# Two-layer mixer and gated feed-forward network with streamed, split weights

A Trainium2 kernel in raw Bass, and a series of changes to it. Each change is traced through the code, then its result is given.

The kernel passes 210 weight slabs of 128 by 1024 values through two buffers, `raw[0]` and `raw[1]`, which the sync queue fills by DMA. The gpsimd engine splits each slab into `w_hi[p]` and `w_lo[p]`, adding two to `split` per slab, and the tensor engine multiplies with both halves, into the two PSUM tensors `pair` for all but the `dft` slabs. A slab load waits until the slab two places before it has been split, and a split waits on `done` until the tensor engine has finished with the buffers it overwrites. Beside the slabs, the sync queue loads 80 rows of `mods` into the two `mod_slot` buffers; the vector engine reduces each row against `c_b` and adds one to `mod_used`. The scalar and vector engines evacuate `pair`, run norms, retention, gating and residuals, and order themselves by per-layer semaphores.

## The inputs

The reference program's inputs, by name, type and shape:

~~~text
x: float32 [1, 512, 1024]
c: float32 [1, 1024]
ctx: float32 [1, 256, 1024]
c_ctx: float32 [1024]
w_mod: float32 [2, 1024, 6144]
b_mod: float32 [2, 6144]
w_in: float32 [2, 1024, 3072]
ret_decay_logit: float32 [2, 2, 8]
mix_conv_w: float32 [2, 3, 256]
w_out: float32 [2, 1024, 1024]
ffn_w_up: float32 [2, 1024, 5632]
ffn_conv_w: float32 [2, 3, 5632]
ffn_w_down: float32 [2, 2816, 1024]
final_norm_g: float32 [1024]
~~~

## The kernel

This version passes the check below. Parts that the changes do not touch are left out, as marked.

~~~python
import concourse.bass as bass
from concourse import mybir
from concourse.alu_op_type import AluOpType as ALU
import numpy as np
P = 128
T, C = 512, 256
TC = T + C
D = 1024
KB = D // P
DEPTH = 2
H, HD = 8, 64
HB = H * HD // P
CH = 128
NLC, NCC = T // CH, C // CH
FB = 256 // P
FG = 64
HID = 2816
NHB = HID // P
GROUPS = [8, 7, 7]
EPS = 1e-6
GRID_W = 64
ROPE_BASE = 10000.0
SH1, SC1, G1, SH2, SC2, G2 = range(6)
Y_ORDER = [6, 7, 0, 1, 2, 3, 4, 5]
def dft_slabs(layer):
    return NLC + (NCC if layer == 0 else 0)
def stream_plan():
    at, plan = 0, {}
    for l in range(DEPTH):
        for name, n in (("kv", 2 * HB), ("q", HB), ("cch", 2 * FB), ("cbf", 2 * FB), ("g", HB),
                        ("dft", dft_slabs(l)), ("out", KB)):
            plan[l, name] = at
            at += n
        for g, n in enumerate(GROUPS):
            plan[l, "up", g] = at
            at += 2 * n
            plan[l, "down", g] = at
            at += KB
    plan["end"] = at
    return plan
PLAN = stream_plan()
def pair_uses(s):
    return (s - sum(dft_slabs(l) for l in range(DEPTH) if PLAN[l, "dft"] < s)) // 2
MOD_ORDER = ([(0, k, b) for k in (SC1, SH1, G1, SH2, SC2, G2) for b in range(KB)]
             + [(1, k, b) for k in (SC1, SH1, G1, SH2, SC2, G2) for b in range(KB)])
MOD_START = 2 * KB
MODS_KVQ = [3, 3, 4, 4, 2, 0]
MODS_LAST = 2
MODS_OUT = 2
MODS_UP = 2
MOD_KIND = [SC1, SH1, G1, SH2, SC2, G2]
def mod_col(l, kind, b=0):
    return (l * 6 + MOD_KIND.index(kind)) * KB + b
# ... lines 54 to 64 left out
            items.append(("state", 0, c, ("f", (c + 1) % 2), ("f", c % 2)))
    return items
def mixer_plan(l):
    steps = []
    for item in retention_plan(l):
        if item[0] == "state":
            steps.append(item)
        else:
            steps += [(name,) + item[1:] for name in ("scores", "out", "sums", "roots")]
    tiles = [("tile", phase, j, k) for phase, n in (("cch", 2 * FB), ("cbf", 2 * FB), ("g", HB))
             for j in range(n) for k in range(KB)]
    plan, used = [], 0
    for n, step in enumerate(steps):
        upto = len(tiles) * (n + 1) // len(steps)
        plan += tiles[used:upto] + [step]
        used = upto
    return plan
def build_program(nc, io):
    fp32, f32r = mybir.dt.float32, mybir.dt.float32r
    ACT = mybir.ActivationFunctionType
    top = [(nc.sbuf_base + 63) // 64 * 64]
    def at(name, shape, offset, dt=fp32):
        return nc.alloc_sbuf_tensor_at(name, shape, dt, offset=offset)
    def new(name, shape, dt=fp32):
        t = at(name, shape, top[0], dt)
        top[0] += (int(np.prod(shape[1:])) * 4 + 31) // 32 * 32
        return t
    x = new("x", [P, KB, TC])
    h_hi = new("h_hi", [P, KB, TC], f32r)
    h_lo = new("h_lo", [P, KB, TC], f32r)
    raw = [new(f"raw{i}", [P, 8 * P]) for i in range(2)]
    w_hi = [new(f"w_hi{i}", [P, 8 * P], f32r) for i in range(2)]
    w_lo = [new(f"w_lo{i}", [P, 8 * P], f32r) for i in range(2)]
    mask = new("mask", [P, 2, 4, CH])
    xi = new("xi", [P, 2, HB, CH])
    rope_cos = new("rope_cos", [P, T])
    rope_sin = new("rope_sin", [P, T])
    ident = new("ident", [P, P])
    chan = new("chan", [P, 2 * P])
    small = new("small", [P, 4])
    eps = new("eps", [P, 1])
    ones = new("ones", [P, 1])
    gate = new("gate", [P, 1])
    root_probe = new("root_probe", [P, 1])
    n_mod = len(MOD_ORDER)
    modv = new("modv", [P, 2, n_mod])
    mod_acc = new("mod_acc", [P, 2, 2])
    vec_w = {"bmod": n_mod, "ffnw": DEPTH * 2 * NHB * 3, "mixw": DEPTH * FB * 3, "fng": KB, "logit": DEPTH * 24}
    vec_at, n = {}, 0
    for k, v in vec_w.items():
        vec_at[k] = n
        n += v
    vecs = new("vecs", [P, n])
    ld = new("ld", [P, DEPTH * 24])
    ldt = new("ldt", [P, 3, DEPTH * 24])
    zeta = new("zeta", [P, 2, H])
    cdec = new("cdec", [P, 2, HB])
    c_cols = new("c_cols", [P, KB, 2])
    rs = new("rs", [P, 8])
    rinv = new("rinv", [P, 8])
    ct = new("ct", [P, TC])
    work = top[0]
    assert work + 92160 <= nc.sbuf_usable_end, (work + 92160, nc.sbuf_usable_end)
    Y = at("Y", [P, KB, TC], work)
    kT = at("kT", [P, HB, TC], work + 24576)
    ktok = at("ktok", [P, NLC + NCC, 4 * P], work + 36864)
    vtok = at("vtok", [P, NLC + NCC, 4 * P], work + 49152)
    z = at("z", [P, FB, TC], work + 61440)
    state = {"b": at("S_b", [P, NLC, HB, P], work + 67584), "f": at("S_f", [P, 2, HB, P], work + 75776)}
    St = at("St", [P, 2, 4, CH], work + 79872)
    osq = at("osq", [P, HB, CH], work + 86016)
    vz = at("vz", [P, H, HD], work + 83968)
    qxi = at("qxi", [P, 2, HB, CH], work + 88064)
    c_b = at("c_b", [P, 2, D], work + 67584)
    mod_slot = [at(f"mod_slot{i}", [P, D], work + 75776 + 4096 * i) for i in range(2)]
    rot = [at(f"rot{i}", [P, T], work + 83968 + 2048 * i) for i in range(2)]
    eb = at("eb", [P, 2, 4, CH], work + 88064)
    G_hi = at("G_hi", [P, NLC, 4 * P], work + 24576, f32r)
    G_lo = at("G_lo", [P, NLC, 4 * P], work + 32768, f32r)
    sg = [at(f"sg{i}", [P, TC], work + 61440 + 3072 * i) for i in range(2)]
    hid_hi = at("hid_hi", [P, max(GROUPS), TC], work, f32r)
    hid_lo = at("hid_lo", [P, max(GROUPS), TC], work + 24576, f32r)
    tv = at("tv", [P, TC], work + 49152)
    tg = at("tg", [P, TC], work + 52224)
    expo = at("expo", [P, 6, CH], work + 55296)
# ... lines 150 to 155 left out
    pair = [nc.alloc_psum_tensor(f"pair{i}", [P, 1024], fp32) for i in range(2)]
    aux01 = nc.alloc_psum_tensor("aux01", [P, 1024], fp32)
    aux23 = nc.alloc_psum_tensor("aux23", [P, 1024], fp32)
    def aux(i):
        return (aux01 if i < 2 else aux23)[:, (i % 2) * 512:(i % 2) * 512 + 512]
    def by_block(bank):
        return bank.rearrange("p (b i) -> p b i", b=HB)
    sem = nc.alloc_semaphore
    def vec(name, i):
        return vecs[:, vec_at[name] + i:vec_at[name] + i + 1]
    def vec_dyn(name, i):
        return vecs[:, bass.ds(i + vec_at[name], 1)]
    def mod(l, st, kind, b):
        i = mod_col(l, kind, b)
        return modv[:, st, i:i + 1]
    loaded = [sem(f"slab_loaded{i}") for i in range(2)]
    split = sem("slab_split")
    done = sem("slab_done")
    drained = [sem(f"pair_drained{i}") for i in range(2)]
    c_loaded, c_ready = sem("c_loaded"), sem("c_ready")
    x_loaded = [sem(f"x_loaded{i}") for i in range(4)]
    consts_loaded = sem("consts_loaded")
    c_cols_loaded, first_loaded = sem("c_cols_loaded"), sem("first_consts_loaded")
    start_loaded = [sem(f"start_mods_loaded{i}") for i in range(8)]
    start_used, start_rows_ready = sem("start_weights_used"), sem("start_rows_ready")
    start_turned, start_ready = sem("start_mods_turned"), sem("start_mods_ready")
    mod_loaded = [sem(f"mod_loaded{i}") for i in range(2)]
    mod_used, mods_ready = sem("mod_used"), sem("mods_ready")
    fills, gate_done = sem("fills_done"), sem("gate_done")
    out_ready, out_stored = sem("out_ready"), sem("out_stored")
    rot_loaded = [sem(f"rot_loaded{i}") for i in range(2)]
    ld_ready = sem("ld_ready")
    dve_chain = sem("dve_chain")
    S = []
    for l in range(DEPTH):
        names = ["decay_exp", "decay_ready", "roped", "tr_done", "v_moved", "k_moved", "conv_done", "vz_ready",
                 "u_done", "state_ready", "qxi_ready", "scores_done", "St_ready", "o_done", "o_copied", "osq_ready",
                 "hsum_done", "hrs_ready", "hrinv_ready", "hbc_done", "o_ready", "G_done", "G_hi_ready", "G_split",
                 "four_ready", "y_ready", "y_hi", "y_split", "tv_ready", "tg_ready", "silu_ready",
                 "p_ready", "hid_hi_ready", "hid_ready"] + (["x1_ctx", "x2_ctx"] if l == 0 else [])
        S.append({n: sem(f"{n}_{l}") for n in names})
    norms = {n: {k: sem(f"{k}_{n}") for k in ("sq_ready", "sq_added", "sums_done", "rs_ready", "rinv_ready", "rbc_ready",
                                             "nt_ready", "hi_ready", "h_ready")}
             for n in ("n1_0", "n2_0", "n1_1", "n2_1", "final")}
    def layer_cols(l):
        return [(0, 0, T), (1, T, TC)] if l == 0 else [(0, 0, T)]
    def drained_by(s):
        even = s - s % 2
        return drained[s % 2], pair_uses(even) + 1
    block = nc.Block()
    with block:
        @block.sync
        def _(sp):
            def load_slab(s, p):
                sp.dma_start(raw[p][:, :], io["slabs"][s, :, :]).then_inc(loaded[p], 16)
            def load_slabs(first, n):
                with sp.Fori(0, n) as i:
                    for p in range(2):
                        sp.wait_ge(split, 2 * (first + p - 1) + 4 * i)
                        load_slab(first + p + 2 * i, p)
            def load_mods(m, n):
                for j in range(m, m + n):
                    if j >= 2:
                        sp.wait_ge(mod_used, j - 1)
                    sp.dma_start(mod_slot[j % 2][:, :], io["mods"][j, :, :]).then_inc(mod_loaded[j % 2], 16)
            for i in range(KB):
                if i == 7:
                    sp.wait_ge(start_used, 1)
                sp.dma_start(start_slot[i % 7][:, :], io["start_mods"][i, :, :]).then_inc(start_loaded[i], 16)
                if 3 <= i < 7:
                    j = i - 3
                    sp.dma_start(x[:, 2 * j:2 * j + 2, :], io["x"][:, 2 * j:2 * j + 2, :]).then_inc(x_loaded[j], 16)
            load_slab(0, 0)
            load_slab(1, 1)
            tab = io["tables"]
            for dst, src in ((rope_cos[:, :], tab[:, 0:T]), (rope_sin[:, :], tab[:, T:2 * T]),
                             (expo[:, :, :].rearrange("p a b -> p (a b)"), tab[:, 2 * T:2 * T + 6 * CH]),
                             (chan[:, :], tab[:, 1920:2176])):
                sp.dma_start(dst, src).then_inc(consts_loaded, 16)
            s, m = 2, 0
            for n_mods in MODS_KVQ:
                load_slabs(s, 1)
                if s == 2:
                    sp.wait_ge(start_turned, 2)
                    for i, name in enumerate(("c", "c_ctx")):
                        sp.dma_start(c_b[:, i, :], io[name].to_broadcast([P, D])).then_inc(c_loaded, 16)
                load_mods(m, n_mods)
                s, m = s + 2, m + n_mods
            load_slabs(s, (PLAN[0, "out"] + 2 - s) // 2)
            sp.wait_ge(S[0]["o_ready"], NLC + NCC)
            for i in range(KB // 2):
                load_mods(m, MODS_OUT)
                m += MODS_OUT
                load_slabs(PLAN[0, "out"] + 2 + 2 * i, 1)
            for g, n in enumerate(GROUPS):
                s = PLAN[0, "up", g]
                if g == 2:
                    load_slabs(s, 1)
                with sp.Fori(0, n - 1) as i:
                    for p in range(2):
                        sp.wait_ge(split, 2 * (s + 1 + p) + 4 * i)
                        load_slab(s + 2 + p + 2 * i, p)
                        sp.wait_ge(mod_used, m + p - 1 + 2 * i)
                        sp.dma_start(mod_slot[p][:, :], io["mods"][2 * i + (m + p), :, :])\
                            .then_inc(mod_loaded[p], 16)
                m += (n - 1) * MODS_UP
                load_slabs(PLAN[0, "down", g], 1)
                load_mods(m, MODS_UP)
                m += MODS_UP
                if g:
                    load_slabs(PLAN[0, "down", g] + 2, KB // 2 - 1)
                    continue
                for i in range(KB // 2):
                    load_mods(m, MODS_OUT)
                    m += MODS_OUT
                    load_slabs(PLAN[0, "down", g] + 2 + 2 * i, 1)
            s = PLAN[1, "kv"]
            load_slabs(s, 1)
            for _ in range(2):
                s += 2
                load_slabs(s, 1)
                load_mods(m, MODS_LAST)
                m += MODS_LAST
            assert MOD_START + m == n_mod
            load_slabs(s + 2, (PLAN["end"] - s - 2) // 2)
            for k in range(KB):
                sp.wait_ge(out_ready, k + 1)
                sp.dma_start(io["out"][k, :, :], fin[:, k, :]).then_inc(out_stored, 16)
            sp.wait_ge(out_stored, 16 * KB)
        @block.gpsimd
        def _(pool):
            nc.gpsimd.memset(eps[:, :], EPS).then_inc(fills, 1)
            nc.gpsimd.memset(ones[:, :], 1.0).then_inc(fills, 1)
            pool.wait_ge(fills, 2)
            def split_slab(p, n, first):
                pool.wait_ge(loaded[p], 16 * (n + 1))
                if not first:
                    pool.wait_ge(done, 2 * n + (p - 1))
                nc.gpsimd.tensor_tensor(gate[:, 0:1], ones[:, 0:1], ones[:, 0:1], ALU.mult).then_inc(gate_done, 1)
                pool.wait_ge(gate_done, 1)
                nc.gpsimd.tensor_scalar(w_hi[p][:, :], raw[p][:, :], 1.0, 1.0, ALU.mult, ALU.mult).then_inc(split, 1)
                pool.wait_ge(split, 4 * n + (2 * p + 1))
                nc.gpsimd.tensor_tensor(w_lo[p][:, :], raw[p][:, :], w_hi[p][:, :].bitcast(fp32),
                                        ALU.subtract).then_inc(split, 1)
            for p in range(2):
                split_slab(p, 0, True)
            with pool.Fori(1, PLAN["end"] // 2) as i:
                for p in range(2):
                    split_slab(p, i, False)
        @block.scalar
        def _(act):
            tab = io["tables"]
            act.dma_start(c_cols[:, :, :], io["c_cols"]).then_inc(c_cols_loaded, 16)
            for dst, src in ((vecs[:, :], io["vecs"]), (ident[:, :], tab[:, 1792:1920]), (small[:, :], tab[:, 2176:2180])):
                act.dma_start(dst, src).then_inc(first_loaded, 16)
            act.wait_ge(c_cols_loaded, 16)
            nc.scalar.activation(c_cols[:, :, :], c_cols[:, :, :], ACT.Silu).then_inc(c_ready, 1)
            act.wait_ge(fills, 2)
            act.wait_ge(first_loaded, 16 * 3)
            act.wait_ge(ld_ready, 1)
            nc.scalar.activation(ldt[:, 0, :], ldt[:, 1, :], ACT.Exp, scale=-1.0).then_inc(ld_ready, 1)
            act.wait_ge(ld_ready, 3)
            def decays(l):
                s, o = S[l], l * 24
                if l:
                    act.wait_ge(S[0]["hid_ready"], NHB)
                act.wait_ge(consts_loaded, 16 * (4 + l))
                for d, dst in ((0, mask), (1, eb)):
                    for hh in range(H):
                        nc.scalar.activation(dst[:, hh % 2, hh // 2, :], expo[:, 2 * d, :], ACT.Exp,
                                             scale=ld[:, o + 8 * d + hh:o + 8 * d + hh + 1]).then_inc(s["decay_exp"], 1)
                for d in range(2):
                    for b in range(HB):
                        q = o + 16 + 4 * d + b
                        nc.scalar.activation(xi[:, d, b, :], expo[:, 4 + d, :], ACT.Exp, scale=ld[:, q:q + 1])\
                            .then_inc(s["decay_exp"], 1)
                    nc.scalar.activation(zeta[:, d, :], ld[:, o + 8 * d:o + 8 * d + 8], ACT.Exp,
                                         scale=small[:, 2 + d:3 + d]).then_inc(s["decay_exp"], 1)
                nc.scalar.activation(cdec[:, :, :].rearrange("p a b -> p (a b)"), ld[:, o + 16:o + 24], ACT.Exp,
                                     scale=float(CH)).then_inc(s["decay_exp"], 1)
            def norm(name, ncol, l, sh, x_ready):
                s = norms[name]
                for k in range(KB):
                    x_ready(k)
                    if k == 0:
                        nc.scalar.activation(root_probe[:, :], eps[:, :], ACT.Sqrt)
                    if k >= 3:
                        act.wait_ge(s["sq_added"], k - 2)
                    nc.scalar.activation((sq[k % 2] if k else sq_sum)[:, 0:ncol], x[:, k, 0:ncol], ACT.Square)\
                        .then_inc(s["sq_ready"], 1)
                act.wait_ge(s["sums_done"], 1)
# ... lines 347 to 359 left out
            def x_after(first_slab, ctx):
                def ready(k):
                    act.wait_ge(*drained_by(first_slab + k))
                    if ctx is not None:
                        act.wait_ge(ctx[0], ctx[1] + k + 1)
                return ready
            for l in range(DEPTH):
# ... lines 367 to 371 left out
                else:
                    norm("n1_1", TC, 1, SH1, x_after(PLAN[0, "down", 2], (S[0]["x2_ctx"], 2 * KB)))
                def copy_out(slab, dst, ncol):
                    p = slab % 2
                    act.wait_ge(done, slab + 1)
                    nc.scalar.activation(dst, pair[p][:, 0:ncol], ACT.Copy).then_inc(drained[p], 1)
                def swap(src, slab, unit):
                    p = unit % 2
                    act.wait_ge(*drained_by(slab))
                    if unit >= 2:
                        act.wait_ge(s["roped"], unit - 1)
                    for g in range(4):
                        a, b = 32 * g, 32 * (g ^ 1)
                        act.dma_start(rot[p][a:a + 32, :], src[b:b + 32]).then_inc(rot_loaded[p], 16)
                kv, q0 = PLAN[l, "kv"], PLAN[l, "q"]
                for j in range(HB):
                    copy_out(kv + 2 * j, kT[:, j, :], TC)
                    swap(kT[:, j, 0:T], kv + 2 * j, j)
                    copy_out(kv + 2 * j + 1, Y[:, j, :], TC)
                    if j == 0:
                        if l == 0:
# ... lines 393 to 398 left out
                for j in range(HB):
# ... lines 400 to 405 left out
                    swap(Y[:, j, 0:T], q0 + j, HB + j)
                def gate(j):
                    slab, p = PLAN[l, "g"] + j, j % 2
                    act.wait_ge(done, slab + 1)
                    if j >= 2:
                        act.wait_ge(s["y_ready"], j - 1)
                    nc.scalar.activation(sg[p][:, 0:nlat], pair[p][:, 0:nlat], ACT.Silu).then_inc(drained[p], 1)
                n = 0
                for step in mixer_plan(l):
                    if step[0] == "tile":
                        _, phase, j, k = step
                        if k < KB - 1:
                            continue
                        slab = PLAN[l, phase] + j
                        if phase == "cch" and j % 2 == 0:
# ... lines 421 to 423 left out
                        elif phase == "g" and j < 2:
                            act.wait_ge(s["conv_done"], FB)
                            gate(j)
                    elif step[0] == "out":
                        col = step[2]
# ... lines 429 to 437 left out
                if l == 0:
                    act.wait_ge(s["o_ready"], n)
                    for i, name in enumerate(("c", "c_ctx")):
                        act.dma_start(c_b[:, i, :], io[name].to_broadcast([P, D])).then_inc(c_loaded, 16)
                    act.dma_start(expo[:, :, :].rearrange("p a b -> p (a b)"), tab[:, 2 * T:2 * T + 6 * CH])\
                        .then_inc(consts_loaded, 16)
                def output_hi(k):
                    if k < HB:
                        act.wait_ge(s["y_ready"], k + 1)
                    elif k == 4:
                        act.wait_ge(s["four_ready"], FB * (2 if l == 0 else 1))
                    elif k == 6:
                        act.wait_ge(s["conv_done"], FB)
                        act.wait_ge(done, PLAN[l, "g"] + HB)
                    nc.scalar.activation(h_hi[:, k, 0:nlat], Y[:, k, 0:nlat], ACT.Copy).then_inc(s["y_hi"], 1)
                for n in range(dft_slabs(l)):
# ... lines 454 to 457 left out
                    if n < 2:
                        gate(2 + n)
                    elif n >= dft_slabs(l) - 2:
                        output_hi(Y_ORDER[n - dft_slabs(l) + 2])
# ... lines 462 to 467 left out
                u = 0
                for g, n in enumerate(GROUPS):
                    s0 = PLAN[l, "up", g]
                    def hidden(i, first):
                        act.wait_ge(done, s0 + 1 + 2 * i)
                        if not first:
                            act.wait_ge(s["hid_ready"], u + i)
                        w = (l * 2 * NHB + u) * 3 + 1 + 3 * i
# ... lines 476 to 485 left out
                    hidden(0, u == 0)
                    with act.Fori(1, n) as i:
                        hidden(i, False)
                    u += n
            norm("final", T, 0, None, x_after(PLAN[1, "down", 2], None))
        @block.vector
        def _(dve):
            steps = [0]
            def chain(ins, base=None):
                steps[0] += 1
                ins.then_inc(dve_chain, 1)
                dve.wait_ge(dve_chain, steps[0] if base is None else base + steps[0])
            def mod_dots(slab, col, acc, used):
                for st in range(2):
                    chain(nc.vector.tensor_tensor_reduce(out=aux01[:, :], in0=slab, in1=c_b[:, st, :], scale=1.0,
                                                         scalar=0.0, op0=ALU.mult, op1=ALU.add,
                                                         accum_out=mod_acc[:, acc, st:st + 1]), mod_dots.base)
                nc.vector.tensor_tensor(modv[:, :, bass.ds(col, 1)], mod_acc[:, acc, :].unsqueeze(2),
                                        vec_dyn("bmod", col).unsqueeze(1).to_broadcast([P, 2, 1]), ALU.add)\
                    .then_inc(used, 1)
            mod_dots.base = None
            def ring_mods(m, n):
                for j in range(m, m + n):
                    dve.wait_ge(mod_loaded[j % 2], 16 * (j // 2 + 1))
                    mod_dots(mod_slot[j % 2][:, :], MOD_START + j, j % 2, mod_used)
            def one_plus(l, kind, ready):
                c = mod_col(l, kind)
                nc.vector.tensor_scalar(modv[:, :, c:c + KB], modv[:, :, c:c + KB], 1.0, None, ALU.add).then_inc(ready, 1)
# ... lines 514 to 540 left out
            def add_square(name, ncol, p, k):
                s = norms[name]
                dve.wait_ge(s["sq_ready"], k + 1)
                if type(k) is not int or k > 1:
                    dve.wait_ge(s["sq_added"], k - 1)
                nc.vector.tensor_tensor(sq_sum[:, 0:ncol], sq_sum[:, 0:ncol], sq[p][:, 0:ncol], ALU.add)\
                    .then_inc(s["sq_added"], 1)
# ... lines 548 to 559 left out
                def first_mods(group, b0, n):
                    dve.wait_ge(start_turned, group + 1)
                    for i, one in ((b0, 1.0), (KB + b0, 0.0)):
                        nc.vector.scalar_tensor_tensor(
                            modv[:, :, i:i + n], aux(1 - group)[:, 2 * i:2 * i + 2 * n].rearrange("p (b s) -> p s b", s=2),
                            one, vecs[:, vec_at["bmod"] + i:vec_at["bmod"] + i + n].unsqueeze(1).to_broadcast([P, 2, n]),
                            ALU.add, ALU.add).then_inc(start_ready, 1)
                    dve.wait_ge(start_ready, 2 * group + 2)
                def scale(k):
                    if name == "n1_0" and k < 2:
                        first_mods(k, k, 1 if k == 0 else KB - 1)
                    for st, a, b in cols:
                        if k == 0:
                            dve.wait_ge(s["rbc_ready"], st + 1)
                        nc.vector.scalar_tensor_tensor(nt[k % 2][:, a:b], aux23[:, a:b], mod(l, st, sc, k),
                                                       x[:, k, a:b], ALU.mult, ALU.mult).then_inc(s["nt_ready"], 1)
# ... lines 576 to 591 left out
            def clear_states():
                for t in state.values():
                    chain(nc.vector.memset(t[:, :, :, :], 0.0))
            m = 0
            for l in range(DEPTH):
# ... lines 597 to 600 left out
                def rope(buf, unit):
                    p = unit % 2
                    dve.wait_ge(rot_loaded[p], 64 * (l * HB + unit // 2 + 1))
                    chain(nc.vector.tensor_tensor(rot[p][:, :], rot[p][:, :], rope_sin[:, :], ALU.mult))
                    chain(nc.vector.tensor_tensor(buf, buf, rope_cos[:, :], ALU.mult))
                    nc.vector.tensor_tensor(buf, buf, rot[p][:, :], ALU.add).then_inc(s["roped"], 1)
                for j in range(HB):
# ... lines 608 to 610 left out
                    if l == 0:
                        if j == 0:
                            dve.wait_ge(c_ready, 2)
                        ring_mods(m, MODS_KVQ[j])
                        m += MODS_KVQ[j]
                    elif j < 2:
                        ring_mods(m, MODS_LAST)
                        m += MODS_LAST
                    if j == 0:
                        decays(l)
# ... lines 621 to 623 left out
                for j in range(HB):
                    if l == 0 and j % 2:
                        ring_mods(m, MODS_KVQ[HB + j // 2])
                        m += MODS_KVQ[HB + j // 2]
                    if j < HB - 1:
                        rope(Y[:, j, 0:T], HB + j)
# ... lines 630 to 650 left out
                for item in mixer_plan(l):
                    if item[0] == "tile":
# ... lines 653 to 661 left out
                        if k == KB - 1 and phase == "g" and j == 0:
                            while conv_due:
                                convolution(conv_due.pop(0))
                        continue
                    if item[0] == "state":
                        _, d, c, prev, nxt = item
# ... lines 668 to 673 left out
                        for hh in range(2):
                            r = slice(HD * hh, HD * hh + HD)
                            U = by_block(aux(3))[r, :, r]
# ... lines 677 to 684 left out
                        dve.wait_ge(s["state_ready"], 2 * n_state)
                        continue
                    name, c, col, fwd, bwd = item
                    q = Y[:, 0:HB, col:col + CH]
# ... lines 689 to 710 left out
                def gated(j):
                    dve.wait_ge(*drained_by(PLAN[l, "g"] + j))
                    nc.vector.tensor_tensor(Y[:, j, 0:nlat], Y[:, j, 0:nlat], sg[j % 2][:, 0:nlat], ALU.mult)\
                        .then_inc(s["y_ready"], 1)
                def output_lo(n):
                    k = Y_ORDER[n]
                    dve.wait_ge(s["y_hi"], n + 1)
                    nc.vector.tensor_tensor(h_lo[:, k, 0:nlat], Y[:, k, 0:nlat], h_hi[:, k, 0:nlat].bitcast(fp32),
                                            ALU.subtract).then_inc(s["y_split"], 1)
# ... lines 720 to 736 left out
                for n in range(2, KB):
                    output_lo(n)
                def residual(first, kind, ctx_ready, ctx_before=0, mods=None, name=None):
                    start, per = steps[0], 0 if mods is None else 4
                    c0 = mod_col(l, kind)
                    for p in range(2):
                        dve.wait_ge(drained[p], pair_uses(first))
                    if ctx_before:
                        dve.wait_ge(ctx_ready, ctx_before)
                    def two_blocks(i):
                        for p in range(2):
                            if mods is not None:
                                mod_dots.base = per * i
                                dve.wait_ge(mod_loaded[p], 16 * (mods // 2 + 1) + 16 * i)
                                mod_dots(mod_slot[p][:, :], 2 * i + (MOD_START + mods + p), p, mod_used)
                                mod_dots.base = None
                            if name and type(i) is not int:
                                add_square(name, nlat, 1 - p, 2 * i + (p - 1))
                            dve.wait_ge(done, first + p + 1 + 2 * i)
                            for st, a0, a1 in reversed(cols):
                                nc.vector.scalar_tensor_tensor(
# ... lines 758 to 760 left out
                    if name:
                        two_blocks(0)
                        steps[0] = start
                    with dve.Fori(1 if name else 0, KB // 2) as i:
                        two_blocks(i)
                    steps[0] = start + per * (KB // 2)
# ... lines 767 to 775 left out
                u = 0
                for g, n in enumerate(GROUPS):
                    s0 = PLAN[l, "up", g]
                    per = 2 * (2 * len(cols) - 1) + (2 * MODS_UP if l == 0 else 0)
                    start = steps[0]
                    with dve.Fori(0, n) as i:
                        base = i * per
                        def outer_taps(t, p, w):
                            ops = []
                            for _, a0, a1 in cols:
                                ops += [(t[:, a0 + 1:a1], pair[p][:, a0:a1 - 1], 0),
                                        (t[:, a0:a1 - 1], pair[p][:, a0 + 1:a1], 2)]
                            for k, (dst, src, tap) in enumerate(ops):
                                ins = nc.vector.scalar_tensor_tensor(dst, src, vec_dyn("ffnw", w + tap), dst,
                                                                     ALU.mult, ALU.add)
# ... lines 791 to 795 left out
                        def block_mods(p):
                            if l == 0:
                                mod_dots.base = base
                                dve.wait_ge(mod_loaded[p], 16 * (m // 2 + 1) + 16 * i)
                                mod_dots(mod_slot[p][:, :], 2 * i + (MOD_START + m + p), p, mod_used)
                                mod_dots.base = None
# ... lines 802 to 817 left out
                    if l == 0:
                        m += MODS_UP * n
                    u += n
                    more = l == 0 and g == 0
                    residual(PLAN[l, "down", g], G2, s.get("x2_ctx"), g * KB if l == 0 else 0, m if more else None,
                             None if g < len(GROUPS) - 1 else "final" if l else "n1_1")
                    if more:
# ... lines 825 to 832 left out
        def _(pe):
            def products(out, cols, w, x_hi, x_lo, first, last, lo_ready):
                wh, wl = w
                for k, (wt, xt) in enumerate(((wh, x_hi), (wl, x_hi), (wh, x_lo))):
                    if k == 2 and lo_ready is not None:
                        pe.wait_ge(*lo_ready)
                    for a, b in cols:
                        ins = nc.tensor.matmul(out[:, a:b], wt, xt[:, a:b], start=first and k == 0, stop=last and k == 2)
                return ins
            def begin(p, s, uses):
                pe.wait_ge(split, 2 * s + 2)
                if uses is not None:
                    pe.wait_ge(drained[p], uses)
            def tile(p, n, order, hi, lo, cols, ready):
                k = order[n]
                hi_ready, lo_ready = ready(n) if ready is not None else (None, None)
                if hi_ready is not None:
                    pe.wait_ge(*hi_ready)
                t = slice(n * P, n * P + P) if order is not Y_ORDER else slice(k * P, k * P + P)
                ins = products(pair[p], cols, (w_hi[p][:, t], w_lo[p][:, t]), hi[:, k, :], lo[:, k, :],
                               n == 0, n == len(order) - 1, lo_ready)
                if n == len(order) - 1:
                    ins.then_inc(done, 1)
            def slab(p, s, uses, order, *rest):
                begin(p, s, uses)
                for n in range(len(order)):
                    tile(p, n, order, *rest)
            def in_turns(n, lag):
                return [(p, k - lag * p) for k in range(n + lag) for p in range(2) if 0 <= k - lag * p < n]
            def last_late(n, others):
                return ([(0, k) for k in range(n - 1)] + [(1, k) for k in range(others)] + [(0, n - 1)]
                        + [(1, k) for k in range(others, n)])
            def first_pair(first, order, hi, lo, cols, ready, turns):
                uses = pair_uses(first) or None
                for p, k in turns:
                    if k == 0:
                        begin(p, first + p, uses)
                    tile(p, k, order, hi, lo, cols, ready)
            def start_mods(k):
                pe.wait_ge(start_loaded[k], 16)
                for j in range(4):
                    ins = nc.tensor.matmul(pair[j // 2][0:2, j % 2 * 512:j % 2 * 512 + 512], c_cols[:, k, :],
                                           start_slot[k % 7][:, j * 512:j * 512 + 512], start=k == 0, stop=k == KB - 1)
                ins.then_inc(start_used, 1)
            def turn_mods():
                pe.wait_ge(start_rows_ready, 2)
                for bank, blocks in ((1, [0]), (0, range(1, KB))):
                    for i in [k + b for k in (0, KB) for b in blocks]:
                        ins = nc.tensor.matmul(aux(bank)[:, 2 * i:2 * i + 2], start_rows[0:2, i * P:i * P + P],
                                               ident[0:2, 0:2], start=True, stop=True)
                    ins.then_inc(start_turned, 1)
            def slabs(first, n, *rest):
                uses = pair_uses(first)
                with pe.Fori(0, n) as i:
                    for p in range(2):
                        slab(p, 2 * i + (first + p), i + uses, *rest)
            def sum_squares(name, ncol):
                s = norms[name]
                for part, (buf, wait) in enumerate(((sq_sum, (s["sq_added"], KB - 2)), (sq[1], (s["sq_ready"], KB)))):
                    pe.wait_ge(*wait)
                    for c in range(ncol // P):
                        ins = nc.tensor.matmul(aux(2)[:, c:c + 1], buf[:, c * P:c * P + P], ones[:, 0:1],
                                               start=part == 0 and c == 0, stop=True, skip_group_check=True)
                ins.then_inc(s["sums_done"], 1)
            def slabs_into_norm(first, order, hi, lo, cols, ready, name, free):
                ncol = cols[-1][1]
                rest = (order, hi, lo, cols, ready)
                first_pair(first, *rest, last_late(len(order), 2 if ncol > T else 4))
                slabs(first + 2, KB // 2 - 1, *rest)
                for w in free:
                    pe.wait_ge(*w)
                sum_squares(name, ncol)
                spread_roots(name, ncol)
            def spread_roots(name, ncol):
                s = norms[name]
                pe.wait_ge(s["rinv_ready"], 1)
                for c in range(ncol // P):
                    ins = nc.tensor.matmul(aux23[:, c * P:c * P + P], rinv[:, c:c + 1].to_broadcast([P, P]),
                                           ident[:, :], start=True, stop=True)
                    if c in (NLC - 1, NLC + NCC - 1):
                        ins.then_inc(s["rbc_ready"], 1)
            pe.wait_ge(fills, 2)
            all_k = list(range(KB))
            for l in range(DEPTH):
# ... lines 917 to 929 left out
                def parts_ready(hi_sem, lo_sem, per):
                    return lambda n: ((hi_sem, per * (n + 1)), (lo_sem, per * (n + 1)))
# ... lines 932 to 935 left out
                for j in range(HB):
                    q = PLAN[l, "q"] + j
                    if j == 1:
                        pe.wait_ge(*drained_by(PLAN[l, "kv"] + 2 * HB - 1))
                        pe.wait_ge(n1["nt_ready"], 2 * KB)
                    elif j == 3:
                        pe.wait_ge(s["roped"], HB)
                    begin(j % 2, q, pair_uses(q - j % 2))
                    for k in range(KB):
# ... lines 945 to 947 left out
                        if n >= 2:
                            last = n - 2
                            if last < NLC + NCC:
                                pe.wait_ge(s["v_moved"], last + 1)
                            else:
                                pe.wait_ge(s["k_moved"], last - (NLC + NCC) + 1)
                        src = Y if j == 1 else kT
                        for b in range(HB):
# ... lines 956 to 961 left out
                def misc_free():
                    if n_state:
                        pe.wait_ge(s["state_ready"], 2 * n_state)
                    if n_chunk:
                        pe.wait_ge(s["o_ready"], n_chunk)
                for item in mixer_plan(l):
# ... lines 968 to 985 left out
                    if name == "scores":
                        if n_chunk == 0:
                            pe.wait_ge(s["roped"], 2 * HB)
                            if l == 0:
                                pe.wait_ge(mod_used, sum(MODS_KVQ))
                        else:
                            pe.wait_ge(s["St_ready"], 2 * n_chunk)
# ... lines 993 to 1035 left out
                def channels(n):
                    if n >= 2:
                        pe.wait_ge(s["G_split"], n - 1)
                    col = n * CH
                    for b in range(FB):
                        ins = nc.tensor.matmul(aux(n % 2)[:, b * 2 * P:(b + 1) * 2 * P], Y[:, 4 + b, col:col + CH],
                                               chan[:, :], start=True, stop=True)
                    ins.then_inc(s["G_done"], 1)
# ... lines 1044 to 1047 left out
                for n in range(nd):
# ... lines 1049 to 1051 left out
                    w = T if n < NLC else C
                    pe.wait_ge(split, 2 * sl + 2)
                    pe.wait_ge(s["G_split"], n + 1)
                    first, last = n in (0, NLC), n in (NLC - 1, nd - 1)
# ... lines 1056 to 1086 left out
def tables():
# ... lines 1088 to 1093 left out
    row, colm = np.repeat(np.arange(rows), GRID_W), np.tile(np.arange(GRID_W), rows)
    ang = np.concatenate([row[:, None] * freq, colm[:, None] * freq], axis=-1).T
    parts.append(np.tile(np.cos(ang), (4, 1)))
    parts.append(np.tile(np.concatenate([-np.sin(ang), np.sin(ang)]), (2, 1)))
    scale = HD ** -0.5
    parts += [np.maximum(diff, 0), (diff >= 0) * scale, np.maximum(-diff, 0), (diff <= 0) * scale]
    parts += [np.tile(i + 1, (P, 1)), np.tile(CH - i, (P, 1))]
# ... lines 1101 to 1107 left out
def token_tables(n):
    t = np.arange(n)
    th = 2 * np.pi * (np.outer(t, t) % n) / n
    both = np.concatenate([np.cos(th), -np.sin(th)], axis=1) / np.sqrt(n)
    out = np.zeros((n // P, P, 8 * P), np.float32)
    out[:, :, :2 * n] = both.reshape(n // P, P, 2 * n)
    return out
def tiles(w, row_blocks):
    cols = w.shape[1] // P
    a = w.reshape(row_blocks, P, cols, P).transpose(2, 1, 0, 3).reshape(cols, P, row_blocks * P)
    if row_blocks < 8:
        a = np.concatenate([a, np.zeros((cols, P, (8 - row_blocks) * P), a.dtype)], axis=2)
    return a
def kernel(x, c, ctx, c_ctx, w_mod, b_mod, w_in, ret_decay_logit, mix_conv_w, w_out, ffn_w_up, ffn_conv_w,
# ... lines 1122 to 1165 left out
    io = {k[3:]: nc.dram_tensor(k, v.shape, mybir.dt.from_np(v.dtype), kind="ExternalInput").ap()
          for k, v in arrays.items()}
    io["out"] = nc.dram_tensor("out", (KB, P, T), mybir.dt.float32, kind="ExternalOutput").ap()
# ... lines 1169 to 1173 left out
~~~

## The check

Each version is built for the chip and then run in the instruction-level simulator with its race detector on. The run must end, and the outputs must be finite and agree with the reference within bounds. A version can fail by a data race (a PSUM bank conflict among them), a semaphore race, a deadlock, NaN or inf, wrong values, a read of memory that it has not written, or a refusal by the build. The simulator fills memory that was never written with NaN and refuses most reads of bytes that still belong to an earlier tile.

## Change 1, to the kernel above

~~~diff
--- before.py
+++ after.py
@@ -258,26 +258,13 @@
                         sp.wait_ge(mod_used, m + p - 1 + 2 * i)
                         sp.dma_start(mod_slot[p][:, :], io["mods"][2 * i + (m + p), :, :])\
                             .then_inc(mod_loaded[p], 16)
-                m += (n - 1) * MODS_UP
-                load_slabs(PLAN[0, "down", g], 1)
-                load_mods(m, MODS_UP)
-                m += MODS_UP
-                if g:
-                    load_slabs(PLAN[0, "down", g] + 2, KB // 2 - 1)
-                    continue
-                for i in range(KB // 2):
-                    load_mods(m, MODS_OUT)
-                    m += MODS_OUT
-                    load_slabs(PLAN[0, "down", g] + 2 + 2 * i, 1)
-            s = PLAN[1, "kv"]
-            load_slabs(s, 1)
-            for _ in range(2):
-                s += 2
-                load_slabs(s, 1)
-                load_mods(m, MODS_LAST)
-                m += MODS_LAST
+                m += n * MODS_UP
+                if g == 0:
+                    load_mods(m, MODS_OUT * KB // 2)
+                    m += MODS_OUT * KB // 2
+            load_mods(m, MODS_LAST * 2)
+            m += MODS_LAST * 2
             assert MOD_START + m == n_mod
-            load_slabs(s + 2, (PLAN["end"] - s - 2) // 2)
             for k in range(KB):
                 sp.wait_ge(out_ready, k + 1)
                 sp.dma_start(io["out"][k, :, :], fin[:, k, :]).then_inc(out_stored, 16)
~~~

On the sync queue, this change removes the slab loads that followed each up loop and those of the second layer, and groups the remaining `mods` loads by count. Two things are to be checked: whether every slab that `split_slab` waits for on `loaded[p]` is still brought into `raw[p]`, and whether each row of `mods` that the vector engine awaits on `mod_loaded` is loaded into its `mod_slot`.

In layer 0, group 0, `s` is 38 and `n` is 8. The seven trips of `sp.Fori(0, n - 1)` load slabs 40 to 53, and the next slab load left on the queue is slab 64 in group 1. Slabs 54 to 63 have no load at all, so `split` stops at 108, while slab 64 itself waits for 126.

For the rows, `m` is 24 at this loop. Seven trips load rows 24 to 37; `m += n * MODS_UP` then gives 40, so rows 38 and 39 are skipped and `load_mods` goes on at row 40, behind `sp.wait_ge(mod_used, j - 1)` with 39. The vector engine's `dve.Fori(0, n)` makes eight trips. In the last, `i` = 7, it needs 20 loads on `mod_loaded[0]`; the even rows 0 to 36 make 19. It has used rows 0 to 37, so `mod_used` is 38.

Sync waits for one more used row, and the vector engine waits for a row that sync has passed over. This circle closes before the missing slabs decide anything: the up trips need only slabs 38 to 53, and slab 64 stands behind row 40. The version deadlocks.

Verdict: it deadlocks.

Result: the version deadlocked.

~~~text
DeadlockException: Deadlock detected!
simulate(): machine quiescent with 8 timeline(s) still parked — deadlock:
  Core 0: DVE waits for SP, SP waits for DVE.
  The program has branches, so an instruction said to be still to come may never run.
  Core 0: DVE is stuck at I-2339 (CustomDveAnt, kernel.py:487): mod_loaded0 (Sem127) is 304 and must be >= 320. SP I-383 (DMACopy, kernel.py:220) would add 16, but SP is stuck at it; 7 more instructions would add to it.
  Core 0: SP is stuck at I-383 (DMACopy, kernel.py:220): mod_used (Sem129) is 38 and must be >= 39. DVE I-2347 (TensorTensor, kernel.py:490) adds 1 on each pass of its loop, and DVE is stuck in that loop at I-2339; 11 more instructions would add to it.
[cut]
~~~

## Change 2, to the kernel above

~~~diff
--- before.py
+++ after.py
@@ -104,7 +104,7 @@
     small = new("small", [P, 4])
     eps = new("eps", [P, 1])
     ones = new("ones", [P, 1])
-    gate = new("gate", [P, 1])
+    gate = new("gate", [P, 2])
     root_probe = new("root_probe", [P, 1])
     n_mod = len(MOD_ORDER)
     modv = new("modv", [P, 2, n_mod])
@@ -225,59 +225,35 @@
                 if 3 <= i < 7:
                     j = i - 3
                     sp.dma_start(x[:, 2 * j:2 * j + 2, :], io["x"][:, 2 * j:2 * j + 2, :]).then_inc(x_loaded[j], 16)
-            load_slab(0, 0)
-            load_slab(1, 1)
             tab = io["tables"]
             for dst, src in ((rope_cos[:, :], tab[:, 0:T]), (rope_sin[:, :], tab[:, T:2 * T]),
                              (expo[:, :, :].rearrange("p a b -> p (a b)"), tab[:, 2 * T:2 * T + 6 * CH]),
                              (chan[:, :], tab[:, 1920:2176])):
                 sp.dma_start(dst, src).then_inc(consts_loaded, 16)
-            s, m = 2, 0
-            for n_mods in MODS_KVQ:
-                load_slabs(s, 1)
-                if s == 2:
+            m = 0
+            for j, n_mods in enumerate(MODS_KVQ):
+                if j == 0:
                     sp.wait_ge(start_turned, 2)
                     for i, name in enumerate(("c", "c_ctx")):
                         sp.dma_start(c_b[:, i, :], io[name].to_broadcast([P, D])).then_inc(c_loaded, 16)
                 load_mods(m, n_mods)
-                s, m = s + 2, m + n_mods
-            load_slabs(s, (PLAN[0, "out"] + 2 - s) // 2)
+                m += n_mods
             sp.wait_ge(S[0]["o_ready"], NLC + NCC)
-            for i in range(KB // 2):
-                load_mods(m, MODS_OUT)
-                m += MODS_OUT
-                load_slabs(PLAN[0, "out"] + 2 + 2 * i, 1)
+            load_mods(m, MODS_OUT * KB // 2)
+            m += MODS_OUT * KB // 2
             for g, n in enumerate(GROUPS):
-                s = PLAN[0, "up", g]
-                if g == 2:
-                    load_slabs(s, 1)
-                with sp.Fori(0, n - 1) as i:
+                with sp.Fori(0, n) as i:
                     for p in range(2):
-                        sp.wait_ge(split, 2 * (s + 1 + p) + 4 * i)
-                        load_slab(s + 2 + p + 2 * i, p)
                         sp.wait_ge(mod_used, m + p - 1 + 2 * i)
                         sp.dma_start(mod_slot[p][:, :], io["mods"][2 * i + (m + p), :, :])\
                             .then_inc(mod_loaded[p], 16)
-                m += (n - 1) * MODS_UP
-                load_slabs(PLAN[0, "down", g], 1)
-                load_mods(m, MODS_UP)
-                m += MODS_UP
-                if g:
-                    load_slabs(PLAN[0, "down", g] + 2, KB // 2 - 1)
-                    continue
-                for i in range(KB // 2):
-                    load_mods(m, MODS_OUT)
-                    m += MODS_OUT
-                    load_slabs(PLAN[0, "down", g] + 2 + 2 * i, 1)
-            s = PLAN[1, "kv"]
-            load_slabs(s, 1)
-            for _ in range(2):
-                s += 2
-                load_slabs(s, 1)
-                load_mods(m, MODS_LAST)
-                m += MODS_LAST
+                m += n * MODS_UP
+                if g == 0:
+                    load_mods(m, MODS_OUT * KB // 2)
+                    m += MODS_OUT * KB // 2
+            load_mods(m, MODS_LAST * 2)
+            m += MODS_LAST * 2
             assert MOD_START + m == n_mod
-            load_slabs(s + 2, (PLAN["end"] - s - 2) // 2)
             for k in range(KB):
                 sp.wait_ge(out_ready, k + 1)
                 sp.dma_start(io["out"][k, :, :], fin[:, k, :]).then_inc(out_stored, 16)
@@ -287,7 +263,9 @@
             nc.gpsimd.memset(eps[:, :], EPS).then_inc(fills, 1)
             nc.gpsimd.memset(ones[:, :], 1.0).then_inc(fills, 1)
             pool.wait_ge(fills, 2)
-            def split_slab(p, n, first):
+            def load_slab(s, p):
+                pool.dma_start(raw[p][:, :], io["slabs"][s, :, :]).then_inc(loaded[p], 16)
+            def split_slab(p, n, first, last):
                 pool.wait_ge(loaded[p], 16 * (n + 1))
                 if not first:
                     pool.wait_ge(done, 2 * n + (p - 1))
@@ -297,11 +275,20 @@
                 pool.wait_ge(split, 4 * n + (2 * p + 1))
                 nc.gpsimd.tensor_tensor(w_lo[p][:, :], raw[p][:, :], w_hi[p][:, :].bitcast(fp32),
                                         ALU.subtract).then_inc(split, 1)
+                if not last:
+                    pool.wait_ge(split, 4 * n + (2 * p + 2))
+                    nc.gpsimd.tensor_tensor(gate[:, 1:2], ones[:, 0:1], ones[:, 0:1], ALU.mult).then_inc(gate_done, 1)
+                    pool.wait_ge(gate_done, 1)
+                    load_slab(2 * n + (2 + p), p)
             for p in range(2):
-                split_slab(p, 0, True)
-            with pool.Fori(1, PLAN["end"] // 2) as i:
+                load_slab(p, p)
+            for p in range(2):
+                split_slab(p, 0, True, False)
+            with pool.Fori(1, PLAN["end"] // 2 - 1) as i:
                 for p in range(2):
-                    split_slab(p, i, False)
+                    split_slab(p, i, False, False)
+            for p in range(2):
+                split_slab(p, PLAN["end"] // 2 - 1, False, True)
         @block.scalar
         def _(act):
             tab = io["tables"]
~~~

This change moves every slab load from the sync queue to the gpsimd queue, all but the first two issued after a split, and leaves sync the `mods` loads without slab loads between them. Two things are to be checked: whether each reload of `raw[p]` starts only after the subtraction into `w_lo[p]` has finished reading it, and whether `mod_slot` is written only when its earlier contents and overlapping buffers are no longer needed.

`split` grows by one from the write of `w_hi[p]` and by one from the subtraction, so slab 2 * n + p is finished at 4 * n + 2 * p + 2. `pool.wait_ge(split, 4 * n + (2 * p + 2))` asks for that count ahead of `load_slab(2 * n + (2 + p), p)` on the same queue, which the Trainium skill's PSUM page calls strict FIFO. Both readers of `raw[p]` have finished before the reload. Calls with `n` from 0 to 103 reload, which with the first two loads makes 210 slabs. The added multiply has its own column, `gate[:, 1:2]`; between two writes of either column stands a `split` wait on a later Pool instruction.

From 2 on, row `j` waits for `mod_used` of `j - 1`, so row `j - 2` has left its slot; `m + p - 1 + 2 * i` is the same count. The rows, 16 + 8 + 16 + 8 + 14 + 14 + 4, make 80, as the assert demands. Among the buffers printed, `mod_slot` overlaps `S_f` and `St`. Row 16 onward waits for `o_ready` of 6; the first 16 rows and the last four are used by the vector engine ahead of the `mixer_plan` loops of layer 0 and layer 1 in turn. Both places hold.

Verdict: it passes the check.

Result: the version passed the check.

## Change 3, on top of change 2

~~~diff
--- before.py
+++ after.py
@@ -104,7 +104,7 @@
     small = new("small", [P, 4])
     eps = new("eps", [P, 1])
     ones = new("ones", [P, 1])
-    gate = new("gate", [P, 2])
+    gate = new("gate", [P, 1])
     root_probe = new("root_probe", [P, 1])
     n_mod = len(MOD_ORDER)
     modv = new("modv", [P, 2, n_mod])
@@ -206,13 +206,6 @@
     with block:
         @block.sync
         def _(sp):
-            def load_slab(s, p):
-                sp.dma_start(raw[p][:, :], io["slabs"][s, :, :]).then_inc(loaded[p], 16)
-            def load_slabs(first, n):
-                with sp.Fori(0, n) as i:
-                    for p in range(2):
-                        sp.wait_ge(split, 2 * (first + p - 1) + 4 * i)
-                        load_slab(first + p + 2 * i, p)
             def load_mods(m, n):
                 for j in range(m, m + n):
                     if j >= 2:
@@ -277,7 +270,7 @@
                                         ALU.subtract).then_inc(split, 1)
                 if not last:
                     pool.wait_ge(split, 4 * n + (2 * p + 2))
-                    nc.gpsimd.tensor_tensor(gate[:, 1:2], ones[:, 0:1], ones[:, 0:1], ALU.mult).then_inc(gate_done, 1)
+                    nc.gpsimd.tensor_tensor(gate[:, 0:1], ones[:, 0:1], ones[:, 0:1], ALU.mult).then_inc(gate_done, 1)
                     pool.wait_ge(gate_done, 1)
                     load_slab(2 * n + (2 + p), p)
             for p in range(2):
~~~

This change deletes the sync queue's `load_slab` and `load_slabs` helpers, narrows `gate` to one column, and points the second gating multiply in `split_slab` at `gate[:, 0:1]`. Two things are to be checked: whether the two multiplies' writes to `gate[:, 0:1]` are ordered as the race detector requires, and whether no remaining code on the sync queue calls either deleted helper.

In `split_slab(0, 0, True, False)` the first multiply writes `gate[:, 0:1]` and takes `gate_done` to 1. The second multiply, behind `pool.wait_ge(split, 4 * n + (2 * p + 2))` with 2, now writes the same column and takes it to 2. The wait after it is `pool.wait_ge(gate_done, 1)`, which the first multiply had already met, so it shows nothing about the second.

Next come the load of slab 2 and `split_slab(1, 0, True, False)`. Its `pool.wait_ge(loaded[1], 16)` counts a DMA issued earlier, and with `first` true there is no wait on `done`. Its first multiply writes `gate[:, 0:1]` again. The last Pool instruction known to be complete is the subtraction into `w_lo[0]`, one before the earlier write, so the two writes are unordered: a data race. On the chip no harm follows: by the Trainium skill's GPSIMD page each Q7 core works through its own 16 partitions in turn, and both writes store 1.0.

Of the sync queue's helpers only `load_mods` is still called. `load_slab(p, p)` and the reload use the function defined under `block.gpsimd`, so the deletion is clean.

Verdict: it fails with a data race.

Result: the version failed with a data race.

~~~text
RaceCondition: Single-core race (core 0)
WRITE(gate_67) without proper synchronization with prior op WRITE(gate_67) which is Pool instruction #13, but this WRITE is only synchronized with Pool instructions through #12.
Prior Instruction I-326 :  PL TensorTensor wait:S[slab_split]>=2 out=[dt.float32@gate_67_set:[[1, 128], [1, 1]]] in=[dt.float32@ones_66_set:[[1, 128], [1, 1]], dt.float32@ones_66_set:[[1, 128], [1, 1]]] op=AluOpType.mult  update:S[gate_done]++1
Current Instruction I-330 :  PL TensorTensor wait:S[slab_loaded1]>=16 out=[dt.float32@gate_67_set:[[1, 128], [1, 1]]] in=[dt.float32@ones_66_set:[[1, 128], [1, 1]], dt.float32@ones_66_set:[[1, 128], [1, 1]]] op=AluOpType.mult  update:S[gate_done]++1
~~~

## Change 4, to the kernel above

~~~diff
--- before.py
+++ after.py
@@ -225,8 +225,6 @@
                 if 3 <= i < 7:
                     j = i - 3
                     sp.dma_start(x[:, 2 * j:2 * j + 2, :], io["x"][:, 2 * j:2 * j + 2, :]).then_inc(x_loaded[j], 16)
-            load_slab(0, 0)
-            load_slab(1, 1)
             tab = io["tables"]
             for dst, src in ((rope_cos[:, :], tab[:, 0:T]), (rope_sin[:, :], tab[:, T:2 * T]),
                              (expo[:, :, :].rearrange("p a b -> p (a b)"), tab[:, 2 * T:2 * T + 6 * CH]),
~~~

This change removes the two sync-queue calls that load slabs 0 and 1 into `raw[0]` and `raw[1]` before the table loads. Two things are to be checked: whether `loaded[0]` and `loaded[1]` still reach the counts that the first `split_slab` calls wait for, and whether the first `load_slabs` wait on `split` can be met.

`split_slab(0, 0, True)` begins with `pool.wait_ge(loaded[p], 16 * (n + 1))`, which is 16 on `loaded[0]`; the call for `p` = 1 asks 16 on `loaded[1]`. Only `load_slab` raises these semaphores. With the two calls gone, the first `load_slab` on the sync queue is the one inside `load_slabs(s, 1)` with `s` = 2. No slab load stands ahead of it, so both counts are 0 when the gpsimd engine arrives.

That load stands behind `sp.wait_ge(split, 2 * (first + p - 1) + 4 * i)`, which with `first` = 2, `p` = 0 and `i` = 0 asks for 2. `split` is raised only in `split_slab`, once by the write of `w_hi[p]` and once by the subtraction, and both stand after the wait on `loaded[0]`. So `split` is 0.

The circle has two members. The gpsimd engine holds at `loaded[0]` with 0 of 16 and needs a slab from sync; sync holds at `split` with 0 of 2 and needs slab 0 split. Neither can move, and the tensor engine's `begin` for slab 0, which needs `split` of 2, stays behind them. The version deadlocks.

Verdict: it deadlocks.

Result: the version deadlocked.

~~~text
DeadlockException: Deadlock detected!
simulate(): machine quiescent with 15 timeline(s) still parked — deadlock:
  Core 0: PL waits for SP, SP waits for PL.
  The program has branches, so an instruction said to be still to come may never run.
  Core 0: PL is stuck at I-751 (TensorTensor, kernel.py:292): slab_loaded0 (Sem100) is 0 and must be >= 16. SP I-146 (DMACopy, kernel.py:210) would add 16, but SP is st
~~~
